# HGRN recurrence reworked to process two 128-row blocks per call in one PSUM bank, with the freed bank given to the projection pool

A Trainium2 kernel in Tile, reviewed for correctness before it was run.

## The reference

~~~python
import jax, jax.numpy as jnp
from jax import lax
import numpy as np
D_MODEL = 1024
BATCH = 1
SEQ = 4096
DEPTH = 1
ATTN_WIDTH = D_MODEL // 2
HGRN_WIDTH = D_MODEL - ATTN_WIDTH
MIX_WIDTH = ATTN_WIDTH + HGRN_WIDTH
ATTN_HEAD_DIM = 64
ATTN_HEADS = ATTN_WIDTH // ATTN_HEAD_DIM
HGRN_EXPAND = 128
HGRN_HEADS = HGRN_WIDTH // HGRN_EXPAND
DILATED_PATTERNS = ((128, 1), (512, 4), (2048, 16))
ATTN_BLOCK = 128
ROPE_THETA = 500000.0
ROPE_DIMS = ATTN_HEAD_DIM // 4
HGRN_CHUNK = 64
NORM_EPS = 1e-6
IN_COLS = 4 * ATTN_WIDTH + 4 * HGRN_WIDTH
kernel_name = "hymba_dilated_attn_hgrn2_hybrid"
def _rmsnorm(x, w):
    xf = x.astype(jnp.float32)
    y = xf * lax.rsqrt(jnp.mean(xf * xf, axis=-1, keepdims=True) + NORM_EPS)
    return (y * w.astype(jnp.float32)).astype(x.dtype)
def _head_rmsnorm(o, w, n_heads):
    b, s, width = o.shape
    oh = o.reshape(b, s, n_heads, width // n_heads)
    oh = oh * lax.rsqrt(jnp.mean(oh * oh, axis=-1, keepdims=True) + NORM_EPS)
    return oh.reshape(b, s, width) * w.astype(jnp.float32)
def _partial_rotary(t, positions):
    half = ROPE_DIMS // 2
    inv_freq = ROPE_THETA ** (-jnp.arange(half, dtype=jnp.float32) * (2.0 / ROPE_DIMS))
    ang = positions.astype(jnp.float32)[..., None] * inv_freq
    cos = jnp.cos(ang)[:, :, None, :]
    sin = jnp.sin(ang)[:, :, None, :]
    t = t.astype(jnp.float32)
    t1, t2, rest = t[..., :half], t[..., half:ROPE_DIMS], t[..., ROPE_DIMS:]
    return jnp.concatenate([t1 * cos - t2 * sin, t2 * cos + t1 * sin, rest], axis=-1)
def _dilated_window_attn(q, k, v, window, dilation):
    b, h, s, e = q.shape
    span = window // dilation
    sub_len = s // dilation
    n_blk = -(-sub_len // ATTN_BLOCK)
    pad = n_blk * ATTN_BLOCK - sub_len
    def to_blocks(t):
        t = t.reshape(b, h, sub_len, dilation, e).transpose(0, 1, 3, 2, 4)
        t = jnp.pad(t, ((0, 0), (0, 0), (0, 0), (0, pad), (0, 0)))
        return t.reshape(b, h, dilation, n_blk, ATTN_BLOCK, e)
    def with_prev(t):
        prev = jnp.concatenate([jnp.zeros_like(t[:, :, :, :1]), t[:, :, :, :-1]], axis=3)
        return jnp.concatenate([prev, t], axis=4)
    qb, kb, vb = to_blocks(q), to_blocks(k), to_blocks(v)
    kw, vw = with_prev(kb), with_prev(vb)
    scores = jnp.einsum('bhrnqe,bhrnke->bhrnqk', qb, kw) * (e ** -0.5)
    qi = jnp.arange(ATTN_BLOCK)[:, None]
    kj = jnp.arange(2 * ATTN_BLOCK)[None, :]
    dist = ATTN_BLOCK + qi - kj
    band = (dist >= 0) & (dist <= span)
    first = (jnp.arange(n_blk) == 0)[:, None, None]
    mask = band[None] & ~(first & (kj < ATTN_BLOCK)[None])
    scores = jnp.where(mask, scores, -jnp.inf)
    m = jnp.max(scores, axis=-1)
    p = jnp.exp(scores - m[..., None])
    l = jnp.sum(p, axis=-1)
    o = jnp.einsum('bhrnqk,bhrnke->bhrnqe', p, vw)
    def from_blocks(t):
        tail = t.shape[5:]
        t = t.reshape(b, h, dilation, n_blk * ATTN_BLOCK, *tail)[:, :, :, :sub_len]
        t = jnp.moveaxis(t, 2, 3)
        return t.reshape(b, h, s, *tail)
    return from_blocks(o), from_blocks(m), from_blocks(l)
def _longnet_mixture(q, k, v):
    outs = [_dilated_window_attn(q, k, v, w, d) for (w, d) in DILATED_PATTERNS]
    m_all = jnp.stack([o[1] for o in outs], axis=0)
    m_top = jnp.max(m_all, axis=0)
    wts = jnp.exp(m_all - m_top)
    num = sum(wts[i][..., None] * outs[i][0] for i in range(len(outs)))
    den = sum(wts[i] * outs[i][2] for i in range(len(outs)))
    return num / den[..., None]
def _hgrn2_chunked(q, k, v, log_f):
    b, h, s, e = q.shape
    ev = v.shape[-1]
    nc = s // HGRN_CHUNK
    rs = lambda t: t.reshape(b, h, nc, HGRN_CHUNK, t.shape[-1])
    q, k, v, log_f = rs(q), rs(k), rs(v), rs(log_f)
    cum = jnp.cumsum(log_f, axis=3)
    last = cum[:, :, :, -1:]
    q_dec = q * jnp.exp(cum)
    k_inv = k * jnp.exp(-cum)
    k_end = k * jnp.exp(last - cum)
    causal = jnp.tril(jnp.ones((HGRN_CHUNK, HGRN_CHUNK), dtype=bool))
    att = jnp.where(causal, jnp.einsum('bhnte,bhnse->bhnts', q_dec, k_inv), 0.0)
    o_intra = jnp.einsum('bhnts,bhnsv->bhntv', att, v)
    chunk_decay = jnp.exp(last[:, :, :, 0])
    def step(state, xs):
        qd, ke, vc, dec = xs
        o = jnp.einsum('bhte,bhev->bhtv', qd, state)
        state = dec[..., None] * state + jnp.einsum('bhte,bhtv->bhev', ke, vc)
        return state, o
    xs = (jnp.moveaxis(q_dec, 2, 0), jnp.moveaxis(k_end, 2, 0),
          jnp.moveaxis(v, 2, 0), jnp.moveaxis(chunk_decay, 2, 0))
    state0 = jnp.zeros((b, h, e, ev), jnp.float32)
    _, o_inter = lax.scan(step, state0, xs)
    o = o_intra + jnp.moveaxis(o_inter, 0, 2)
    return o.reshape(b, h, s, ev)
def setup_inputs(seed: int = 0) -> dict:
    key = jax.random.key(seed)
    ks = jax.random.split(key, 10)
    x = jax.random.normal(ks[0], (BATCH, SEQ, D_MODEL), jnp.float32)
    offset = jax.random.randint(ks[1], (BATCH, 1), 0, 4096, dtype=jnp.int32)
    positions = (offset + jnp.arange(SEQ, dtype=jnp.int32)[None, :]).astype(jnp.int32)
    w_in = jax.random.normal(ks[2], (DEPTH, D_MODEL, IN_COLS), jnp.float32) * D_MODEL ** -0.5
    w_out = jax.random.normal(ks[3], (DEPTH, MIX_WIDTH, D_MODEL), jnp.float32) * MIX_WIDTH ** -0.5
    mix_norm_w = 1.0 + 0.02 * jax.random.normal(ks[4], (DEPTH, D_MODEL), jnp.float32)
    attn_out_norm_w = 1.0 + 0.02 * jax.random.normal(ks[5], (DEPTH, ATTN_WIDTH), jnp.float32)
    hgrn_out_norm_w = 1.0 + 0.02 * jax.random.normal(ks[6], (DEPTH, HGRN_WIDTH), jnp.float32)
    hgrn_lb_raw = 0.1 * jax.random.normal(ks[7], (DEPTH + 1, HGRN_WIDTH), jnp.float32)
    final_norm_w = 1.0 + 0.02 * jax.random.normal(ks[8], (D_MODEL,), jnp.float32)
    return {"x": x, "positions": positions, "w_in": w_in, "w_out": w_out,
            "mix_norm_w": mix_norm_w, "attn_out_norm_w": attn_out_norm_w,
            "hgrn_out_norm_w": hgrn_out_norm_w, "hgrn_lb_raw": hgrn_lb_raw,
            "final_norm_w": final_norm_w}
def reference(x, positions, w_in, w_out, mix_norm_w, attn_out_norm_w,
              hgrn_out_norm_w, hgrn_lb_raw, final_norm_w):
    b, s, _ = x.shape
    f32 = jnp.float32
    lower_bounds = jnp.cumsum(jax.nn.softmax(hgrn_lb_raw.astype(f32), axis=0), axis=0)
    split_at = [ATTN_WIDTH * i for i in range(1, 5)] + \
               [4 * ATTN_WIDTH + HGRN_WIDTH * i for i in range(1, 4)]
    for layer in range(DEPTH):
        hn = _rmsnorm(x, mix_norm_w[layer])
        proj = hn @ w_in[layer]
        aq, ak, av, ag, hq, hf, hi, hg = jnp.split(proj, split_at, axis=-1)
        aq = _partial_rotary(aq.reshape(b, s, ATTN_HEADS, ATTN_HEAD_DIM), positions)
        ak = _partial_rotary(ak.reshape(b, s, ATTN_HEADS, ATTN_HEAD_DIM), positions)
        av = av.reshape(b, s, ATTN_HEADS, ATTN_HEAD_DIM).astype(f32)
        bhse = lambda t: t.transpose(0, 2, 1, 3)
        attn = _longnet_mixture(bhse(aq), bhse(ak), bhse(av))
        attn = attn.transpose(0, 2, 1, 3).reshape(b, s, ATTN_WIDTH)
        lb = lower_bounds[layer]
        f = lb + (1.0 - lb) * jax.nn.sigmoid(hf.astype(f32))
        hkey = 1.0 - f
        hquery = jax.nn.silu(hq.astype(f32))
        hh = lambda t: t.reshape(b, s, HGRN_HEADS, HGRN_EXPAND).transpose(0, 2, 1, 3)
        rec = _hgrn2_chunked(hh(hquery), hh(hkey), hh(hi.astype(f32)), hh(jnp.log(f)))
        rec = rec.transpose(0, 2, 1, 3).reshape(b, s, HGRN_WIDTH)
        y_attn = _head_rmsnorm(attn, attn_out_norm_w[layer], ATTN_HEADS) * jax.nn.silu(ag.astype(f32))
        y_hgrn = _head_rmsnorm(rec, hgrn_out_norm_w[layer], HGRN_HEADS) * jax.nn.silu(hg.astype(f32))
        mixed = jnp.concatenate([y_attn, y_hgrn], axis=-1).astype(x.dtype)
        x = x + mixed @ w_out[layer]
    return _rmsnorm(x, final_norm_w)
_first_inputs = setup_inputs
def setup_inputs(seed=0):
    import zlib
    import numpy as np
    out = dict(_first_inputs(seed))
    spreads = {}
    factors = {}
    for name, (base, spread) in spreads.items():
        noise = np.random.default_rng([zlib.crc32(name.encode()), seed]).standard_normal(out[name].shape)
        drawn = base * np.exp(spread * noise) if base else spread * noise
        out[name] = __import__('jax').numpy.asarray(drawn.astype(out[name].dtype))
    for name, factor in factors.items():
        out[name] = (out[name] * factor).astype(out[name].dtype)
    return out
_narrow_inputs = setup_inputs
def setup_inputs(seed=0):
    out = dict(_narrow_inputs(seed))
    wider = {'mix_norm_w': 3.6,
     'attn_out_norm_w': 8.65,
     'hgrn_out_norm_w': 8.59,
     'hgrn_lb_raw': 12.0,
     'final_norm_w': 3.37}
    for name, times in wider.items():
        mean = out[name].mean()
        out[name] = (mean + times * (out[name] - mean)).astype(out[name].dtype)
    return out
_drawn_inputs = setup_inputs
def setup_inputs(seed=0):
    import zlib
    import numpy as np
    out = dict(_drawn_inputs(seed))
    spreads = {}
    factors = {}
    for name, (base, spread) in spreads.items():
        noise = np.random.default_rng([zlib.crc32(name.encode()), seed]).standard_normal(out[name].shape)
        drawn = base * np.exp(spread * noise) if base else spread * noise
        out[name] = __import__('jax').numpy.asarray(drawn.astype(out[name].dtype))
    for name, factor in factors.items():
        out[name] = (out[name] * factor).astype(out[name].dtype)
    return out
~~~

## The kernel before

This version passed the check below.

Parts that the change does not touch are left out, as marked.

~~~python
from contextlib import ExitStack
import numpy as np
import concourse.bacc as bacc
import concourse.bass as bass
import concourse.tile as tile
from concourse import mybir
from concourse._compat import with_exitstack
from concourse.bass_utils import run_bass_kernel_spmd
F32 = mybir.dt.float32
F32R = mybir.dt.float32r
I32 = mybir.dt.int32
U8 = mybir.dt.uint8
AF = mybir.ActivationFunctionType
ALU = mybir.AluOpType
AX = mybir.AxisListType
PSUM = bass.MemoryType.PSUM
DRAM = bass.MemoryType.DRAM
S = 4096
D = 1024
NB = 32
KT = 8
NH = 8
EPS = 1e-6
NEG = -1e30
TWO_PI = 6.283185307179586
# ... lines 26 to 28 left out
MAGIC = 12582912.0
BIG = 1.0e19
ORDER = ["A0", "A1", "A2", "A3", "H0", "H1", "H2", "H3"]
def cols(t, r, d, j, n, p=slice(None)):
    return t[p].rearrange("p (g r u) -> p r g u", r=d, u=8)[:, r, 16 * j : 16 * (j + n)]
@with_exitstack
def layer(ctx: ExitStack, tc: tile.TileContext, x, xT, xP, pos, w_in, w_out, nw, anw, hnw, lbraw, fnw,
          ident_in, mask_in, trih_in, invf_in, out):
    nc = tc.nc
    V, A, G, T = nc.vector, nc.scalar, nc.gpsimd, nc.tensor
    dma = nc.sync.dma_start
    const = ctx.enter_context(tc.tile_pool(name="const", bufs=1))
    dram = ctx.enter_context(tc.tile_pool(name="scratch", bufs=1, space=DRAM))
    qk_d = [dram.tile([128, 4, S], F32, name=f"qk_d{p}") for p in range(4)]
    v_d = [dram.tile([S, 2, 128], F32, name=f"v_d{p}") for p in range(4)]
    xh_d = [dram.tile([4, 128, 1024], F32, name=f"xh_d{t}") for t in range(NB // 2)]
    sg_d = dram.tile([S, 512], F32, name="sg_d")
    y_d = dram.tile([S, D], F32, name="y_d")
    ml_d = dram.tile([NH, 2, 2, S], F32, name="ml_d")
    omlb_d = dram.tile([1, 512], F32, name="omlb_d")
    rstd_d = dram.tile([1, S], F32, name="rstd_d")
    ident = const.tile([128, 128], F32, name="ident")
    mask = const.tile([128, 3, 256], F32, name="mask")
    caus = const.tile([128, 128], U8, name="caus")
    nwt = const.tile([128, KT], F32, name="nwt")
    nnwt = const.tile([128, KT], F32, name="nnwt")
    mid = ExitStack()
    wp = mid.enter_context(tc.tile_pool(name="wp", bufs=8))
    xp = mid.enter_context(tc.tile_pool(name="xp", bufs=2))
    one = ExitStack()
    p1p = one.enter_context(tc.tile_pool(name="p1p", bufs=2))
    ssq = p1p.tile([128, NB], F32, name="ssq", bufs=1)
    rstd = p1p.tile([128, NB], F32, name="rstd", bufs=1)
    rcos = p1p.tile([128, NB, 16], F32, name="rcos", bufs=1)
    rsin = p1p.tile([128, NB, 16], F32, name="rsin", bufs=1)
    rstdn = const.tile([128, NB], F32, name="rstdn")
    dma(nwt, nw)
    V.tensor_scalar(nnwt, nwt, -1.0, None, op0=ALU.mult)
    def rotary_tables():
        su = p1p.tile([128, 2, 512], F32, name="C", bufs=3).rearrange("p g c -> p (g c)")
# ... lines 69 to 89 left out
    def constants():
        trih = p1p.tile([128, 128], F32, name="trih", tag="gvA", bufs=1)
# ... lines 92 to 94 left out
    def lower_bounds():
        lb = p1p.tile([4, 2, 128], F32, name="lb", tag="sg")
        mx = p1p.tile([4, 128], F32, name="lbm", bufs=1)
# ... lines 98 to 106 left out
    def rsqrt(pool, u, n, scale, eps, tag):
        m = pool.tile([128, n], F32, name=tag + "m")
        V.tensor_scalar(m, u, scale, eps, op0=ALU.mult, op1=ALU.add)
        r = pool.tile([128, n], F32, name=tag + "r")
        A.activation(r, m, AF.Ln)
        A.activation(r, r, AF.Exp, scale=-0.5)
        q = pool.tile([128, n], F32, name=tag + "q")
# ... lines 114 to 118 left out
    def after(i, j):
        tc.add_manual_dep(i.ins, j.ins.name, mybir.DependencyInfo(mybir.DependencyClass.NoSync, mybir.DependencyReason.DATA),
                          reason="order of accumulation groups in a bank")
    def fetch_w(g, k, rp, tag, bufs):
        raw = rp.tile([128, 512], F32, name=tag, bufs=bufs)
        dma(raw, w_in[g, k])
        return raw
    def load_w(g, raws=()):
        for k in range(KT):
            raw = raws[k] if k < len(raws) else fetch_w(g, k, xp, "raw", 3)
            hi = wp.tile([128, 512], F32R, name="whi", bufs=8)
            lo = wp.tile([128, 512], F32R, name="wlo", bufs=8)
# ... lines 131 to 135 left out
    def split_tile(src, lo_eng, pool, tag, bufs):
        t = pool.tile([128, 1024], F32R, name=tag, bufs=bufs)
# ... lines 138 to 143 left out
    def project(X, W):
        ps = ps_t.tile([128, 512], F32, name="att")
        for k in range(KT):
            hi, lo = X[k // 4]
            c = slice((k % 4) * 128, (k % 4 + 1) * 128)
            whi, wlo = W[k]
            T.matmul(ps, hi[:, c], whi, start=(k == 0), stop=False)
            T.matmul(ps, hi[:, c], wlo, start=False, stop=False)
            T.matmul(ps, lo[:, c], whi, start=False, stop=(k == KT - 1))
        return ps
    def load_pair(t, g):
        res = []
        with tc.high_priority():
            for q in range(4):
                if g == 4:
                    raw = xp.tile([128, 512], F32, name="raw", bufs=3)
# ... lines 160 to 162 left out
                else:
                    xs = xp.tile([128, 1024], F32R, name="xs", bufs=5)
                    dma(xs.bitcast(F32), xh_d[t][q])
                res.append(parts(xs))
        return res
    def accumulate(groups):
        first = None
        for k in range(KT):
            for g, (o, pairs) in enumerate(groups):
                for n, (l, r) in enumerate(pairs(k)):
                    m = T.matmul(o, l, r, start=first is None, stop=(k == KT - 1 and g == len(groups) - 1 and n == 2))
                    if first is None:
                        first = m
                    elif k == 0 and n == 0:
                        after(m, first)
    def project_T(X, W):
        ps = ps_p.tile([128, 512], F32, name="proj")
        def pairs(c):
            def f(k):
                xs = slice(k % 2 * 256, k % 2 * 256 + 256)
                (xh, xl), (wh, wl) = X[k // 2], W[k]
                return (wh[:, c], xh[:, xs]), (wh[:, c], xl[:, xs]), (wl[:, c], xh[:, xs])
            return f
        accumulate([(ps[:, 256 * n : 256 * (n + 1)], pairs(slice(128 * n, 128 * (n + 1)))) for n in range(2)])
        return ps
    def project_N(X, W):
        ps = ps_p.tile([128, 512], F32, name="proj")
        def pairs(n):
            def f(k):
                a = k % 2 * 256 + n * 128
                xs, c = slice(a, a + 128), slice(256, 512)
                (xh, xl), (wh, wl) = X[k // 2], W[k]
                return (xh[:, xs], wh[:, c]), (xh[:, xs], wl[:, c]), (xl[:, xs], wh[:, c])
# ... lines 196 to 198 left out
    def row_stats(t):
        s2 = p1p.tile([128, 2, 2], F32, name="s2")
        for i in range(2):
            for h in range(2):
                xr = xp.tile([128, 512], F32, name="raw", bufs=3)
                dma(xr, x[(2 * t + i) * 128 : (2 * t + i + 1) * 128, h * 512 : (h + 1) * 512])
                A.activation(xr, xr, AF.Square, accum_out=s2[:, i, h : h + 1])
        V.tensor_add(ssq[:, 2 * t : 2 * t + 2], s2[:, :, 0], s2[:, :, 1])
        r = rsqrt(p1p, ssq[:, 2 * t : 2 * t + 2], 2, 1.0 / D, EPS, "rs")
# ... lines 208 to 212 left out
    def attn_rows(P, b, C, gv):
        bs = slice(b * 128, (b + 1) * 128)
        t2 = p1p.tile([128, 2, 4, 16], F32, name="rot")
        c = C[:, :, 0:256].rearrange("p g (q e) -> p g q e", q=4)
        for n in range(2):
            sn = rsin[:, b : b + 1, 8 * n : 8 * n + 8].unsqueeze(1).to_broadcast([128, 2, 4, 8])
            V.tensor_mul(t2[:, :, :, 8 * n : 8 * n + 8], c[:, :, :, 8 - 8 * n : 16 - 8 * n], sn)
        c16 = c[:, :, :, 0:16]
        V.tensor_mul(c16, c16, rcos[:, b : b + 1, :].unsqueeze(1).to_broadcast([128, 2, 4, 16]))
        V.tensor_add(c16, c16, t2)
        hl = p1p.tile([128, 2, 2, 128], F32R, name="hl")
# ... lines 224 to 228 left out
        pt_ = ps_x.tile([128, 512], F32, name="tr")
        for g in range(2):
            for q in range(2):
                T.transpose(pt_[:, g * 256 + q * 128 : g * 256 + (q + 1) * 128], C[:, g, q * 128 : (q + 1) * 128], ident)
        st = p1p.tile([128, 2, 4, 128], F32R, name="stk")
        p4 = pt_.rearrange("p (g n c) -> p g n c", g=2, n=2)
        A.activation(st[:, :, 0:2], p4, AF.Copy)
        V.tensor_sub(st[:, :, 2:4], p4, st[:, :, 0:2].bitcast(F32))
        for g in range(2):
            dma(qk_d[2 * P + g][:, :, bs], st[:, g].bitcast(F32))
        e = p1p.tile([128, 2, 128], F32, name="sg")
        A.activation(e, C[:, :, 384:512], AF.Exp, scale=-1.0)
        sigm(e)
        V.tensor_mul(e, e, C[:, :, 384:512])
        V.tensor_mul(e, e, gv)
        dma(sg_d[bs, P * 256 : (P + 1) * 256], e.rearrange("p g c -> p (g c)"))
    hst = {}
    def load_vec(pool, p):
        c = slice(p * 128, (p + 1) * 128)
        v0 = pool.tile([128, 128], F32, name="gv0H", bufs=1)
        dma(v0, hnw[:, c].partition_broadcast(128))
        v1 = pool.tile([128, 2], F32, name="gv1", bufs=2)
        dma(v1[:, 0:1], omlb_d[:, c].rearrange("o c -> c o"))
        V.tensor_scalar(v1[:, 1:2], v1[:, 0:1], -1.0, None, op0=ALU.mult)
        return v0, v1
    def hgrn_gates(t, ps):
        omlb, nomlb = hvec[1][:, 0:1], hvec[1][:, 1:2]
        rb = hp.tile([128, 256], F32, name="hrb", bufs=1)
        dma(rb, rstd_d[:, t * 256 : (t + 1) * 256].partition_broadcast(128))
        z = hp.tile([128, 2, 256], F32, name="hz", bufs=1)
        e = hp.tile([128, 2, 256], F32, name="he", bufs=1)
        V.tensor_tensor(z, ps.rearrange("p (a c) -> p a c", a=2), rb.unsqueeze(1).to_broadcast([128, 2, 256]), op=ALU.mult)
        A.activation(e, z, AF.Exp, scale=-1.0)
        sigm(e)
        G.tensor_tensor(z[:, 1], z[:, 1], e[:, 1], op=ALU.mult)
        cum = hp.tile([128, 256], F32, name="hcum", bufs=1)
        A.activation(cum, e[:, 0], AF.Ln, scale=nomlb, bias=1.0)
        V.tensor_tensor_scan(cum, keep, cum, 0.0, op0=ALU.mult, op1=ALU.add)
        c2 = cum.rearrange("p (n c) -> p n c", n=2)
        V.scalar_tensor_tensor(c2, c2[:, :, 127:128].to_broadcast([128, 2, 128]), -0.5, c2, op0=ALU.mult, op1=ALU.add)
        ea = hp.tile([128, 256], F32, name="hea", bufs=2)
        A.activation(ea, cum, AF.Exp)
        A.activation(cum, cum, AF.Exp, scale=-1.0)
        qd = hp.tile([128, 256], F32, name="hqd", bufs=2)
        G.tensor_tensor(qd, z[:, 1], ea, op=ALU.mult)
        kd = hp.tile([128, 256], F32, name="hkd", bufs=2)
        V.scalar_tensor_tensor(kd, e[:, 0], omlb, cum, op0=ALU.mult, op1=ALU.mult)
        return qd, kd, ea
    def hgrn_values(t, ps):
        n0 = 2 * t % 4
        if n0 == 0:
            hst["gv"] = hp.tile([128, 4, 256], F32, name="hgv", bufs=2)
            hst["ss"] = hp.tile([128, 4], F32, name="hss", bufs=2)
        gv = hst["gv"][:, n0 : n0 + 2]
        for n in range(2):
            b = 2 * t + n
            A.activation(gv[:, n], ps[:, 256 * n : 256 * (n + 1)], AF.Copy, scale=rstdn[:, b : b + 1])
        e = hp.tile([128, 2, 128], F32, name="heg", bufs=1)
        A.activation(e, gv[:, :, 0:128], AF.Exp, scale=-1.0)
        sigm(e)
        G.tensor_tensor(gv[:, :, 0:128], gv[:, :, 0:128], e, op=ALU.mult)
        G.tensor_tensor(gv[:, :, 0:128], gv[:, :, 0:128], hvec[0].unsqueeze(1).to_broadcast([128, 2, 128]), op=ALU.mult)
    def hgrn_block(hh, b, qd, kd, g):
        st = hst
        vo = st["gv"][:, b % 4, 128:256]
        p = ps_h.tile([128, 512], F32, name=f"hp{b % 2 + 1}")
        T.transpose(p[:, 0:128], kd, ident)
        k = hp.tile([128, 128], F32, name="hk", bufs=2)
        A.activation(k, p[:, 0:128], AF.Copy)
        T.matmul(p[0:64, 0:128], kd[:, 0:64], qd, start=True, stop=True)
        T.matmul(p[64:128, 64:128], kd[:, 64:128], qd[:, 64:128], start=True, stop=True)
        att = atts[b % 2]
        V.copy_predicated(att, caus, p[:, 0:128])
        kv = T.matmul(p[:, 128:256], k, vo, start=True, stop=True)
        po = p[:, 256:384]
        o1 = T.matmul(po, att, vo, start=True, stop=(b == 0))
        after(o1, kv)
        if b > 0:
            sp = hp.tile([128, 128], F32, name="hs", bufs=2)
            V.tensor_scalar(sp, st["R"], st["g"], g, op0=ALU.mult, op1=ALU.mult)
            T.matmul(po, qd, sp, start=False, stop=True)
        R = hp.tile([128, 128], F32, name="hR", bufs=2)
        if b > 0:
            V.tensor_add(R, p[:, 128:256], sp)
        else:
            V.tensor_copy(R, p[:, 128:256])
        st["R"], st["g"] = R, g
        A.activation(vo, po, AF.Copy)
        A.activation(p[:, 384:512], vo, AF.Square, accum_out=st["ss"][:, b % 4 : b % 4 + 1])
        if b % 4 == 3:
            r = rsqrt(hp, st["ss"], 4, 1.0 / 128, EPS, "hr")
            gv = st["gv"]
            for i in range(4):
                V.scalar_tensor_tensor(gv[:, i, 128:256], gv[:, i, 128:256], r[:, i : i + 1], gv[:, i, 0:128],
                                       op0=ALU.mult, op1=ALU.mult)
            b0 = b - 3
            yv = y_d[b0 * 128 : (b0 + 4) * 128, 512 + hh * 128 : 512 + (hh + 1) * 128].rearrange("(i r u) c -> i u r c", r=16, u=8)
            for i in range(4):
                dma(yv[i], gv[:, i, 128:256])
    def load_qk(h, c0, n):
        cs = slice(c0, c0 + n)
        qk = qk_d[h // 2][64 * (h % 2) : 64 * (h % 2) + 64]
        for t, u0, u1 in ((KH, 1, 1), (KL, 3, 3), (QS, 0, 2)):
            dma(t[0:64, cs].bitcast(F32), qk[:, u0, cs])
            dma(t[64:128, cs].bitcast(F32), qk[:, u1, cs])
    def queries(d, r, j0):
        if d == 1:
            return QS[:, 128 * j0 : 128 * (j0 + 4)]
        q = tp.tile([128, 512], F32R, name="qc", bufs=2)
        if d == 16:
            v = QS.rearrange("p (g r u) -> p r g u", r=16, u=8)[:, r : r + 2]
            G.tensor_copy(q.rearrange("p (r g u) -> p r g u", r=2, u=8), v)
        else:
            G.tensor_copy(q.rearrange("p (g u) -> p g u", u=8), cols(QS, r, d, j0, 4))
        return q
    def score(h, d, r, j0, q, ml, loc):
        ps = ps_t.tile([128, 512], F32, name="att")
        pt = tp.tile([128, 512], F32, name="pt", bufs=5)
        off = 0
        parts = []
        for j in (j0, j0 + 1):
            nk = 2 if j else 1
            o = ps[:, off : off + 128 * nk]
            ks = (r, d, j - nk + 1, nk)
            T.matmul(o, q[:, j % 2 * 128 : (j % 2 + 1) * 128], cols(KH, *ks), start=True, stop=False)
            T.matmul(o, q[:, j % 2 * 128 : (j % 2 + 1) * 128], cols(KL, *ks), start=False, stop=True)
            parts.append((j, nk, o, off))
            off += 128 * nk
        for j, nk, o, off in parts:
            if d == 1:
                m, l = ml[:, 0, j, 2:3], ml[:, 1, j, 2:3]
            else:
                c = j * d + r
                m, l = ml[:, 0, c : c + 1], ml[:, 1, c : c + 1]
            p_ = pt[:, off : off + 128 * nk]
            V.tensor_tensor_reduce(out=p_, in0=o, in1=mask[:, (1, 4, 16).index(d), 256 - 128 * nk : 256], scale=-0.125, scalar=3e38,
                                   op0=ALU.add, op1=ALU.min, accum_out=m)
            A.activation(p_, p_, AF.Exp, scale=-1.0, bias=m, accum_out=l)
            for k in range(nk):
                loc[(j - nk + 1 + k, j)] = pt[:, off + 128 * k : off + 128 * (k + 1)]
    def flip(d, j0, nb, loc):
        units = [(k, q) for k in (j0, j0 + 1) for q in (k, k + 1) if q < nb]
        w = 128 * len(units)
        ps = ps_t.tile([128, 512], F32, name="att")
        for n, u in enumerate(units):
            T.transpose(ps[:, n * 128 : (n + 1) * 128], loc[u], ident)
        ph = tp.tile([128, 512], F32R, name="ph", bufs=4)
        pl = tp.tile([128, 512], F32R, name="pl", bufs=4)
        A.activation(ph[:, :w], ps[:, :w], AF.Copy)
        V.tensor_sub(pl[:, :w], ps[:, :w], ph[:, :w].bitcast(F32))
        return {u: (ph, pl, n * 128) for n, u in enumerate(units)}
    def weigh(seq, out):
        po = ps_o.tile([128, 512], F32, name="po")
        steps = [(v, pp[:, o : o + 128 * n], c, n) for (v, (ph, pl, o), c, n) in seq for pp in (ph, pl)]
        for s, (v, rh, c, n) in enumerate(steps):
            T.matmul(po[:, 128 * c : 128 * (c + n)], v, rh, start=(s == 0), stop=(s == len(steps) - 1))
        return po
    def other(po, o, c=slice(0, 512)):
        t = tp.tile([128, 512], F32, name="pot", bufs=2)
        A.activation(t[o : o + 64, c], po[64 - o : 128 - o, c], AF.Copy)
        return t[o : o + 64, c]
    def exchange(h, di, ml, nat):
        d = (16, 4)[di]
        md = ml_d[h, di]
        ps = ps_t.tile([64, 128], F32, name="att")
        T.transpose(ps, ml.rearrange("i q c -> i (q c)"), ident)
        mt = tp.tile([64, 128], F32, name="mt", tag="mr", bufs=1)
        V.tensor_copy(mt, ps)
        for q in range(2):
            if d == 16:
                mv = md[q].rearrange("(j g r u) -> j r g u", g=16, r=d, u=8)
                for j in range(2):
                    dma(mv[j], mt[32 * q + 16 * j : 32 * q + 16 * (j + 1)].rearrange("r (g u) -> r g u", u=8))
            else:
                mv = md[q].rearrange("(j g r u) -> r j g u", g=16, r=d, u=8)
                for r in range(d):
                    dma(mv[r], mt[32 * q + r : 32 * (q + 1) : d].rearrange("j (g u) -> j g u", u=8))
        mr = tp.tile([32, 2, 128], F32, name="mr", tag="mr", bufs=1)
        dma(mr, md.rearrange("q (b i) -> b q i", i=128))
        return mr
    def arrive(di, mr, nat):
        ps = ps_t.tile([128, 2, 32], F32, name="att")
        for q in range(2):
            T.transpose(ps[:, q], mr[:, q], ident[0:32, 0:32])
        V.tensor_copy(nat[:, :, :, di], ps)
    def head(h):
        p, i = h // 2, h % 2
        nat = tp.tile([128, 2, NB, 3], F32, name="nat", bufs=2)
        pend = []
        for di, d in enumerate((16, 4, 1)):
            nb = NB // d
            sv = v_d[p].rearrange("(j g r u) q c -> r j g u q c", g=16, r=d, u=8)
            ml = nat if d == 1 else tp.tile([128, 2, NB], F32, name="ml", bufs=1)
            loc = {}
            ready = []
            for r in range(d):
                loc[r] = {}
                for j in range(0, nb, 2):
                    ready.append(("s", r, j))
            flips = [(r, j, min(j + 2, nb - 2)) for r in range(d) for j in range(0, nb, 2)]
            fl, carry, grp = {}, None, []
            vh = None
            for n in range(len(ready) + 2):
                if n < len(ready):
# ... lines 433 to 438 left out
                while flips and flips[0][0] * (nb // 2) + flips[0][2] // 2 <= done:
                    r, j, _ = flips.pop(0)
                    first = (j % 4 == 0) if d != 16 else (r % 2 == 0)
                    if first:
                        vh = tp.tile([128, 4, 128], F32R, name="vh", bufs=3)
# ... lines 444 to 446 left out
                        elif d == 4:
                            for n2 in range(4):
                                dma(vh[:, n2].bitcast(F32), sv[r, j + n2, :, :, i, :])
                        else:
                            dma(vh.bitcast(F32), v_d[p][j * 128 : (j + 4) * 128, i, :].rearrange("(j p) c -> p j c", p=128))
                        fl = {}
# ... lines 453 to 457 left out
                    if d == 16:
                        r0 = r - 1
                        seq = [(vh[:, 2 * n2], fl[(r0 + n2, 0, 0)], 2 * n2, 2) for n2 in range(2)]
                        seq += [(vh[:, 2 * n2 + 1], fl[(r0 + n2, 1, 1)], 2 * n2 + 1, 1) for n2 in range(2)]
                        po = weigh(seq, None)
                        pv = po.rearrange("p (r g u) -> p r g u", r=2, u=8)
                        V.tensor_tensor(OA[0:64].rearrange("p (g r u) -> p r g u", r=16, u=8)[:, r0 : r0 + 2],
                                        pv[0:64], other(po, 0).rearrange("p (r g u) -> p r g u", r=2, u=8), op=ALU.add)
                        yield 1.0
                        continue
# ... lines 468 to 483 left out
                    if g % 2 == 0:
                        o1 = tp.tile([128, 512], F32, name="o1", bufs=2)
# ... lines 486 to 499 left out
    def finish(h, b0, o1, nat):
        bs = slice(b0 * 128, (b0 + 8) * 128)
        sg = tp.tile([128, 8, 64], F32, name="sgt", bufs=1)
        dma(sg, sg_d[bs, 64 * h : 64 * h + 64].rearrange("(i p) c -> p i c", p=128))
        nm, ls = nat[:, 0, b0 : b0 + 8], nat[:, 1, b0 : b0 + 8]
        top = tp.tile([128, 8], F32, name="top", bufs=1)
        V.tensor_reduce(top, nm, axis=AX.X, op=ALU.min)
        wt = tp.tile([128, 8, 3], F32, name="wt", bufs=1)
        V.tensor_sub(wt, top.unsqueeze(2).to_broadcast([128, 8, 3]), nm)
        A.activation(wt, wt, AF.Exp)
        dw = tp.tile([128, 8, 3], F32, name="dw", bufs=1)
        V.tensor_mul(dw, wt, ls)
        den = tp.tile([128, 8], F32, name="den", bufs=1)
        V.reduce_sum(den, dw, axis=AX.X)
        V.tensor_mul(den, den, den)
        pr = tp.tile([128, 8, 3, 64], F32, name="pr", bufs=1)
        for u in range(4):
            ps = ps_t.tile([128, 2, 3, 64], F32, name="att")
# ... lines 518 to 530 left out
        ss = tp.tile([128, 8], F32, name="nss", bufs=1)
# ... lines 532 to 538 left out
    HEAD_COST = 48 * 2 + 24 + 4 * 4.5
    def attention():
# ... lines 541 to 543 left out
        for h in range(NH):
            yield from head(h)
    def take(budget):
        while budget > 0 and queue:
            c = next(queue[0], None)
# ... lines 549 to 554 left out
    ps_m = psq.enter_context(tc.tile_pool(name="ps_m", bufs=5, space=PSUM))
    ps_x = psq.enter_context(tc.tile_pool(name="ps_x", bufs=3, space=PSUM))
    w1 = one.enter_context(tc.tile_pool(name="w1", bufs=20))
    def plain_w(P, j):
        res = []
        for k in range(4):
            raw = fetch_w(2 * P, 4 * j + k, xp, "raw", 3)
            hi = wp.tile([128, 512], F32R, name="whi", bufs=8)
            lo = wp.tile([128, 512], F32R, name="wlo", bufs=8)
            s = nwt[:, 4 * j + k : 4 * j + k + 1]
            A.activation(hi, raw, AF.Copy, scale=s)
            V.scalar_tensor_tensor(lo, raw, s, hi.bitcast(F32), op0=ALU.mult, op1=ALU.subtract)
            res.append((hi, lo))
        return res
    def summed_w(P, W):
        W.update({n: [None] * 4 for n in ("T1", "T2", "T3", "T4", "B22")})
        for k in range(4):
            B = []
            for j in range(2):
                tag, shape, bufs, dt = ("stk", [128, 2, 4, 128], 2, F32R) if 2 * k + j in (3, 4) else ("C", [128, 2, 512], 3, F32)
                r = p1p.tile(shape, dt, name=tag, bufs=bufs)
                if dt == F32R:
                    r = r.rearrange("p n q c -> p n (q c)").bitcast(F32)
                s = nwt[:, 4 * j + k : 4 * j + k + 1]
                for n in range(2):
                    dma(r[:, n], w_in[2 * P + n, 4 * j + k])
                    A.activation(r[:, n], r[:, n], AF.Copy, scale=s)
                B += [r[:, 0], r[:, 1]]
            b11, b12, b21, b22 = B
# ... lines 584 to 587 left out
            t2 = p1p.tile([128, 512], F32, name="tmp", bufs=2)
# ... lines 589 to 595 left out
    def load_unit(t, then=None):
        a, X = {}, {}
        for i, j in ((0, 0), (1, 0), (1, 1), (0, 1)):
            a[i, j] = p1p.tile([128, 512], F32, name="xr", bufs=5)
            dma(a[i, j], xT[2 * t + i, :, j * 512 : (j + 1) * 512])
        def split(name, src, eng):
            X[name] = parts(split_tile(src, eng, *((p1p, "ss", 3) if name in ("S2", "S3", "S4") else (xp, "xs", 5))))
        split("A11", a[0, 0], V)
        if then:
            then()
        s1 = p1p.tile([128, 512], F32, name="tmp", bufs=2)
        G.tensor_tensor(s1, a[1, 1], a[1, 0], op=ALU.add)
        s2 = p1p.tile([128, 512], F32, name="tmp", bufs=2)
# ... lines 609 to 617 left out
        return X
    def half(ps, X, W, start=True):
        for k in range(4):
            c = slice(k * 128, (k + 1) * 128)
            (hi, lo), (whi, wlo) = X, W[k]
            T.matmul(ps, hi[:, c], whi, start=start and k == 0, stop=False, skip_group_check=not start)
            T.matmul(ps, hi[:, c], wlo, start=False, stop=False, skip_group_check=not start)
            T.matmul(ps, lo[:, c], whi, start=False, stop=(k == 3), skip_group_check=not start)
    def plain_products(t, X, W, C0, third=True):
        pa = ps_m.tile([128, 512], F32, name="m")
        half(pa, X["A11"], W["B11"])
        u2 = p1p.tile([128, 512], F32, name="u2", bufs=2)
        A.activation(u2, pa, AF.Copy)
        pe = None
        if third:
            pe = ps_m.tile([128, 512], F32, name="m")
            half(pe, X["S4"], W["B22"])
        half(pa, X["A12"], W["B21"], start=False)
        A.activation(C0[:, 0], pa, AF.Copy, scale=rstd[:, 2 * t : 2 * t + 1])
        return u2, pe
    def unit_rows(P, t, X, W, gv, C0, begun):
        u2, pe = begun
        b0, b1 = 2 * t, 2 * t + 1
        C1 = p1p.tile([128, 2, 512], F32, name="C", bufs=3)
        if pe is None:
            pe = ps_m.tile([128, 512], F32, name="m")
            half(pe, X["S4"], W["B22"])
        pb = ps_m.tile([128, 512], F32, name="m")
        half(pb, X["S2"], W["T2"])
        V.tensor_tensor(u2, pb, u2, op=ALU.add)
        pc = ps_m.tile([128, 512], F32, name="m")
        half(pc, X["S1"], W["T1"])
        u4 = p1p.tile([128, 512], F32, name="u4", bufs=1)
        V.tensor_tensor(u4, pc, u2, op=ALU.add)
        V.tensor_tensor(C0[:, 1], pe, u4, op=ALU.add)
        A.activation(C0[:, 1], C0[:, 1], AF.Copy, scale=rstd[:, b0 : b0 + 1])
        pd = ps_m.tile([128, 512], F32, name="m")
        half(pd, X["S3"], W["T3"])
        V.tensor_tensor(C1[:, 1], pd, u4, op=ALU.add)
        half(pd, X["A22"], W["T4"], start=False)
        V.tensor_tensor(C1[:, 0], pd, u2, op=ALU.add)
        A.activation(C1, C1, AF.Copy, scale=rstd[:, b1 : b1 + 1])
        attn_rows(P, b0, C0, gv)
        attn_rows(P, b1, C1, gv)
    def row_tile():
        return p1p.tile([128, 2, 512], F32, name="C", bufs=3)
    rotary_tables()
    W = {"B11": plain_w(0, 0)}
# ... lines 666 to 668 left out
    X = load_unit(0, tables_done)
# ... lines 670 to 672 left out
    for P in range(2):
        if P:
            W = {"B11": plain_w(1, 0), "B21": plain_w(1, 1)}
            summed_w(1, W)
        gv = p1p.tile([128, 2, 128], F32, name="gvA", bufs=1)
        dma(gv, anw[:, P * 256 : (P + 1) * 256].rearrange("o (g c) -> o g c", g=2).partition_broadcast(128))
        early = None
        for t in range(NB // 2):
            if not P and t != 1:
                row_stats(t)
            if early:
                C0, begun = early
                early = None
            else:
                C0 = row_tile()
                begun = plain_products(t, X, W, C0)
            Xn = load_unit((t + 1) % (NB // 2)) if (P, t) != (1, NB // 2 - 1) else None
            if (P, t) == (0, 0):
                row_stats(1)
                C0n = row_tile()
                early = C0n, plain_products(1, Xn, W, C0n, third=False)
            unit_rows(P, t, X, W, gv, C0, begun)
            X = Xn
            if (P, t) == (0, 3):
                lower_bounds()
            if (P, t) == (1, 2):
                pr_ = ps_x.tile([128, 512], F32, name="tr")
                T.transpose(pr_[0:32, 0:128], rstd, ident)
                rr = p1p.tile([32, 128], F32, name="rr", bufs=1)
                V.tensor_copy(rr.rearrange("b (u r) -> b r u", r=16), pr_[0:32, 0:128].rearrange("b (r u) -> b r u", u=8))
                T.transpose(pr_[:, 128:160], rr, ident[0:32, 0:32])
                V.tensor_copy(rstdn, pr_[:, 128:160])
                dma(rstd_d.rearrange("o (b p) -> (o b) p", p=128), rr)
    one.close()
    psq.close()
    ps_p = ctx.enter_context(tc.tile_pool(name="ps_p", bufs=1, space=PSUM))
    ps_t = ctx.enter_context(tc.tile_pool(name="ps_t", bufs=4, space=PSUM))
    ps_o = ctx.enter_context(tc.tile_pool(name="ps_o", bufs=1, space=PSUM))
    ps_h = ctx.enter_context(tc.tile_pool(name="ps_h", bufs=1, space=PSUM))
    two = ExitStack()
    big = two.enter_context(tc.tile_pool(name="big", bufs=1))
    tp = two.enter_context(tc.tile_pool(name="tp", bufs=2))
    QS = big.tile([128, S], F32R, name="QS")
    KH = big.tile([128, S], F32R, name="KH")
    KL = big.tile([128, S], F32R, name="KL")
    OA = big.tile([128, S], F32, name="OA")
    queue = [attention()]
    rate = NH * HEAD_COST / (4 * NB - 20)
    left = 0.0
    three = ExitStack()
    hp = three.enter_context(tc.tile_pool(name="hp", bufs=1))
    atts = []
    for i in range(2):
        t = hp.tile([128, 128], F32, name=f"att{i}", bufs=1)
        V.memset(t, 0.0)
        atts.append(t)
    keep = hp.tile([128, 256], F32, name="keep", bufs=1)
    V.memset(keep, 1.0)
    V.memset(keep[:, 0:256:128], 0.0)
    X = load_pair(0, 4)
    W = list(load_w(4))
    for _ in range(4):
        next(queue[0])
    for g in range(4, 8):
        hvec = load_vec(hp, g - 4)
        for t in range(NB // 2):
            qd, kd, ea = hgrn_gates(t, project_T(X, W))
            hgrn_values(t, project_N(X, W))
            if (g, t) != (7, NB // 2 - 1):
                X = load_pair((t + 1) % (NB // 2), g + (t + 1) // (NB // 2))
            for n in range(2):
                c = slice(128 * n, 128 * (n + 1))
                hgrn_block(g - 4, 2 * t + n, qd[:, c], kd[:, c], ea[:, 128 * n + 127 : 128 * n + 128])
                left = take(left + rate)
        if g < 7:
            W = list(load_w(g + 1))
    def fetch_wo(n, k, rp, tag, bufs):
        raw = rp.tile([128, 512], F32, name=tag, bufs=bufs)
        dma(raw, w_out[k * 128 : (k + 1) * 128, n * 512 : (n + 1) * 512])
        return raw
    def split_wo(raw, hi, lo):
        A.activation(hi, raw, AF.Copy)
        V.tensor_sub(lo, raw, hi.bitcast(F32))
        return hi, lo
    def load_y(b):
        res = []
        for hf in range(2):
            yt = xp.tile([128, 512], F32, name="raw", bufs=3)
            dma(yt, y_d[b * 128 : (b + 1) * 128, hf * 512 : (hf + 1) * 512])
            pt_ = ps_h.tile([128, 512], F32, name=f"hp{hf + 1}")
            for k in range(4):
                c = slice(k * 128, (k + 1) * 128)
                T.transpose(pt_[:, c], yt[:, c], ident)
            res.append(parts(split_tile(pt_, V, xp, "xs", 5)))
        return res
    WO = [[], []]
    for k in range(KT):
        raw = fetch_wo(0, k, xp, "raw", 3)
        WO[0].append(split_wo(raw, wp.tile([128, 512], F32R, name="whi", bufs=8), wp.tile([128, 512], F32R, name="wlo", bufs=8)))
    three.close()
    fp = two.enter_context(tc.tile_pool(name="fp", bufs=2))
    raws = [fetch_wo(1, k, fp, "woraw", 4) for k in range(4)]
    fnwt = fp.tile([128, D], F32, name="fnwt", bufs=1)
    dma(fnwt, fnw.partition_broadcast(128))
    take(10 ** 9)
    Y = [load_y(0), load_y(1)]
    ps0 = [project(Y[0], WO[0]), project(Y[1], WO[0])]
    w1hi = big.tile([128, S], F32R, name="w1hi", tag="QS")
    w1lo = big.tile([128, S], F32R, name="w1lo", tag="KH")
    xr4 = big.tile([128, S], F32, name="xr4", tag="KL")
    for k in range(KT):
        raw = raws[k] if k < 4 else fetch_wo(1, k, fp, "woraw", 4)
        c = slice(k * 512, (k + 1) * 512)
        WO[1].append(split_wo(raw, w1hi[:, c], w1lo[:, c]))
    xrs = {}
    def residual(b, n, ps):
        if b not in xrs:
            xrs[b] = xr4[:, b % 4 * D : (b % 4 + 1) * D]
            dma(xrs[b], x[b * 128 : (b + 1) * 128, :])
        cn = slice(n * 512, (n + 1) * 512)
        V.tensor_add(xrs[b][:, cn], ps, xrs[b][:, cn])
    def final_norm(b):
        xr = xrs.pop(b)
        ss = fp.tile([128, 2], F32, name="fss")
        for n in range(2):
            sq = fp.tile([128, 512], F32, name="fsq")
            A.activation(sq, xr[:, n * 512 : (n + 1) * 512], AF.Square, accum_out=ss[:, n : n + 1])
        V.tensor_add(ss[:, 0:1], ss[:, 0:1], ss[:, 1:2])
        r = rsqrt(fp, ss[:, 0:1], 1, 1.0 / D, EPS, "fr")
        V.scalar_tensor_tensor(xr, xr, r, fnwt, op0=ALU.mult, op1=ALU.mult)
        dma(out[b * 128 : (b + 1) * 128, :].rearrange("(u r) c -> r u c", r=16), xr)
    for b in range(2):
# ... lines 805 to 809 left out
    for b in range(2, NB):
        Yb, Yn = Yn, load_y(b + 1) if b + 1 < NB else None
        for n in range(2):
            residual(b, n, project(Yb, WO[n]))
# ... lines 814 to 816 left out
def kernel(x, positions, w_in, w_out, mix_norm_w, attn_out_norm_w, hgrn_out_norm_w, hgrn_lb_raw, final_norm_w):
# ... lines 818 to 822 left out
    for name in ORDER:
        p = int(name[1])
        if name[0] == "A":
            for t in range(4):
                idx.append(np.arange(128) + 512 * t + 128 * p)
        else:
            for t in (1, 0, 3, 2):
                idx.append(np.arange(128) + 2048 + 512 * t + 128 * p)
    idx = np.concatenate(idx)
    w = np.ascontiguousarray(w_in[0][:, idx].reshape(KT, 128, 8, 512).transpose(2, 0, 1, 3))
    i = np.arange(128)
    ms = []
    for m in (16, 4, 1):
        n = m * (i // (8 * m) * 8 + i % 8) + i // 8 % m
        for lower in (False, True):
            ms.append(np.where((n[:, None] >= n[None, :]) if lower else (n[:, None] <= n[None, :]), 0.0, NEG).astype(f))
    arrays = {
        "x": xc,
# ... lines 841 to 851 left out
        "mask_in": np.concatenate(ms, axis=1).reshape(128, 3, 256),
        "trih_in": ((i[:, None] <= i[None, :]) - 0.5).astype(f),
        "invf_in": np.tile((f(500000.0) ** (-np.arange(8, dtype=f) * f(0.125))).astype(f), (128, 1)),
    }
    nc = bacc.Bacc("TRN2", target_bir_lowering=False, num_devices=1)
    args = [nc.dram_tensor(n, a.shape, mybir.dt.from_np(a.dtype), kind="ExternalInput").ap() for n, a in arrays.items()]
    o = nc.dram_tensor("out", (S, D), F32, kind="ExternalOutput").ap()
    with tile.TileContext(nc, schedule_with_timeline_sim=True) as tc:
        layer(tc, *args, o)
    r = run_bass_kernel_spmd(nc, [arrays], core_ids=[0])
    return r.results[0]["out"].reshape(1, S, D)
~~~

## The change

The change merges two calls of `hgrn_block` into one `hgrn_pair`, so that transposes, the PSUM copy, the causal select and the output copy each cover both 128-row blocks of a projection unit. Both blocks share one PSUM bank: columns 0:256 hold transposes, then scores, then outputs, and 256:512 hold the two key-value products. The freed bank goes to `ps_p`, so projections are double-buffered and `load_y` takes its transposes there. The carried state is scaled with one per-partition multiply per block.

~~~diff
--- before.py
+++ after.py
@@ -287,42 +287,56 @@
         A.activation(e, gv[:, :, 0:128], AF.Exp, scale=-1.0)
         sigm(e)
         G.tensor_tensor(gv[:, :, 0:128], gv[:, :, 0:128], e, op=ALU.mult)
         G.tensor_tensor(gv[:, :, 0:128], gv[:, :, 0:128], hvec[0].unsqueeze(1).to_broadcast([128, 2, 128]), op=ALU.mult)
-    def hgrn_block(hh, b, qd, kd, g):
-        st = hst
-        vo = st["gv"][:, b % 4, 128:256]
-        p = ps_h.tile([128, 512], F32, name=f"hp{b % 2 + 1}")
-        T.transpose(p[:, 0:128], kd, ident)
-        k = hp.tile([128, 128], F32, name="hk", bufs=2)
-        A.activation(k, p[:, 0:128], AF.Copy)
-        T.matmul(p[0:64, 0:128], kd[:, 0:64], qd, start=True, stop=True)
-        T.matmul(p[64:128, 64:128], kd[:, 64:128], qd[:, 64:128], start=True, stop=True)
-        att = atts[b % 2]
-        V.copy_predicated(att, caus, p[:, 0:128])
-        kv = T.matmul(p[:, 128:256], k, vo, start=True, stop=True)
-        po = p[:, 256:384]
-        o1 = T.matmul(po, att, vo, start=True, stop=(b == 0))
-        after(o1, kv)
-        if b > 0:
-            sp = hp.tile([128, 128], F32, name="hs", bufs=2)
-            V.tensor_scalar(sp, st["R"], st["g"], g, op0=ALU.mult, op1=ALU.mult)
-            T.matmul(po, qd, sp, start=False, stop=True)
-        R = hp.tile([128, 128], F32, name="hR", bufs=2)
-        if b > 0:
-            V.tensor_add(R, p[:, 128:256], sp)
-        else:
-            V.tensor_copy(R, p[:, 128:256])
-        st["R"], st["g"] = R, g
-        A.activation(vo, po, AF.Copy)
-        A.activation(p[:, 384:512], vo, AF.Square, accum_out=st["ss"][:, b % 4 : b % 4 + 1])
-        if b % 4 == 3:
+    def hgrn_pair(hh, t, qd, kd, ea):
+        st, n0 = hst, 2 * t % 4
+        p = ps_h.tile([128, 512], F32, name="hp1")
+        both = [slice(128 * n, 128 * (n + 1)) for n in range(2)]
+        vo = [st["gv"][:, n0 + n, 128:256] for n in range(2)]
+        for c in both:
+            T.transpose(p[:, c], kd[:, c], ident)
+        k = hp.tile([128, 256], F32, name="hk", bufs=1)
+        A.activation(k, p[:, 0:256], AF.Copy)
+        for c in both:
+            T.matmul(p[0:64, c], kd[:, c.start : c.start + 64], qd[:, c], start=True, stop=True)
+        for c in both:
+            T.matmul(p[64:128, c.start + 64 : c.stop], kd[:, c.start + 64 : c.stop], qd[:, c.start + 64 : c.stop],
+                     start=True, stop=True)
+        V.copy_predicated(att.rearrange("p (n c) -> p n c", n=2), caus.unsqueeze(1).to_broadcast([128, 2, 128]),
+                          p[:, 0:256].rearrange("p (n c) -> p n c", n=2))
+        last = None
+        for n, c in enumerate(both):
+            last = T.matmul(p[:, 256 + 128 * n : 384 + 128 * n], k[:, c], vo[n], start=True, stop=True)
+        for n, c in enumerate(both):
+            b = 2 * t + n
+            if b:
+                sp = hp.tile([128, 128], F32, name="hs", bufs=2)
+                V.tensor_scalar(sp, st["R"], st["g"], None, op0=ALU.mult)
+            m = T.matmul(p[:, c], att[:, c], vo[n], start=True, stop=(b == 0))
+            after(m, last)
+            last = m
+            if b:
+                last = T.matmul(p[:, c], qd[:, c], sp, start=False, stop=True)
+                after(last, m)
+            R = hp.tile([128, 128], F32, name="hR", bufs=2)
+            kv = p[:, 256 + 128 * n : 384 + 128 * n]
+            if b:
+                V.tensor_add(R, kv, sp)
+            else:
+                V.tensor_copy(R, kv)
+            st["R"], st["g"] = R, ea[:, c.stop - 1 : c.stop]
+        vo2 = st["gv"][:, n0 : n0 + 2, 128:256]
+        A.activation(vo2, p[:, 0:256].rearrange("p (n c) -> p n c", n=2), AF.Copy)
+        for n in range(2):
+            A.activation(k[:, 0:128], vo[n], AF.Square, accum_out=st["ss"][:, n0 + n : n0 + n + 1])
+        if n0 == 2:
             r = rsqrt(hp, st["ss"], 4, 1.0 / 128, EPS, "hr")
             gv = st["gv"]
             for i in range(4):
                 V.scalar_tensor_tensor(gv[:, i, 128:256], gv[:, i, 128:256], r[:, i : i + 1], gv[:, i, 0:128],
                                        op0=ALU.mult, op1=ALU.mult)
-            b0 = b - 3
+            b0 = 2 * t - 2
             yv = y_d[b0 * 128 : (b0 + 4) * 128, 512 + hh * 128 : 512 + (hh + 1) * 128].rearrange("(i r u) c -> i u r c", r=16, u=8)
             for i in range(4):
                 dma(yv[i], gv[:, i, 128:256])
     def load_qk(h, c0, n):
@@ -704,9 +718,9 @@
                 V.tensor_copy(rstdn, pr_[:, 128:160])
                 dma(rstd_d.rearrange("o (b p) -> (o b) p", p=128), rr)
     one.close()
     psq.close()
-    ps_p = ctx.enter_context(tc.tile_pool(name="ps_p", bufs=1, space=PSUM))
+    ps_p = ctx.enter_context(tc.tile_pool(name="ps_p", bufs=2, space=PSUM))
     ps_t = ctx.enter_context(tc.tile_pool(name="ps_t", bufs=4, space=PSUM))
     ps_o = ctx.enter_context(tc.tile_pool(name="ps_o", bufs=1, space=PSUM))
     ps_h = ctx.enter_context(tc.tile_pool(name="ps_h", bufs=1, space=PSUM))
     two = ExitStack()
@@ -720,13 +734,10 @@
     rate = NH * HEAD_COST / (4 * NB - 20)
     left = 0.0
     three = ExitStack()
     hp = three.enter_context(tc.tile_pool(name="hp", bufs=1))
-    atts = []
-    for i in range(2):
-        t = hp.tile([128, 128], F32, name=f"att{i}", bufs=1)
-        V.memset(t, 0.0)
-        atts.append(t)
+    att = hp.tile([128, 256], F32, name="att", bufs=1)
+    V.memset(att, 0.0)
     keep = hp.tile([128, 256], F32, name="keep", bufs=1)
     V.memset(keep, 1.0)
     V.memset(keep[:, 0:256:128], 0.0)
     X = load_pair(0, 4)
@@ -739,12 +750,11 @@
             qd, kd, ea = hgrn_gates(t, project_T(X, W))
             hgrn_values(t, project_N(X, W))
             if (g, t) != (7, NB // 2 - 1):
                 X = load_pair((t + 1) % (NB // 2), g + (t + 1) // (NB // 2))
-            for n in range(2):
-                c = slice(128 * n, 128 * (n + 1))
-                hgrn_block(g - 4, 2 * t + n, qd[:, c], kd[:, c], ea[:, 128 * n + 127 : 128 * n + 128])
-                left = take(left + rate)
+            left = take(left + rate)
+            hgrn_pair(g - 4, t, qd, kd, ea)
+            left = take(left + rate)
         if g < 7:
             W = list(load_w(g + 1))
     def fetch_wo(n, k, rp, tag, bufs):
         raw = rp.tile([128, 512], F32, name=tag, bufs=bufs)
@@ -758,9 +768,9 @@
         res = []
         for hf in range(2):
             yt = xp.tile([128, 512], F32, name="raw", bufs=3)
             dma(yt, y_d[b * 128 : (b + 1) * 128, hf * 512 : (hf + 1) * 512])
-            pt_ = ps_h.tile([128, 512], F32, name=f"hp{hf + 1}")
+            pt_ = ps_p.tile([128, 512], F32, name="proj")
             for k in range(4):
                 c = slice(k * 128, (k + 1) * 128)
                 T.transpose(pt_[:, c], yt[:, c], ident)
             res.append(parts(split_tile(pt_, V, xp, "xs", 5)))
~~~

## The check

The check is the build for the chip, then a run in the instruction-level simulator with its race detector on. The run must end, and the outputs must be finite and agree with the reference within bounds. The ways it can end:

A. it passes
B. a data race: two accesses to the same memory (SBUF, PSUM or DRAM) that nothing orders, a PSUM bank conflict among them
C. a semaphore race: a wait that different increments can meet, or an increment or clear that is not ordered with a wait and can change what the wait sees
D. deadlock or hang: instructions wait on each other for ever, whether the build finds the cycle, the simulator stops, or the run times out
E. NaN or inf turns up in an output or on the way
F. wrong values: finite, but they differ from the reference by more than the check allows
G. a read of memory that was never written or still holds another tile's data, or an access out of bounds
H. the build refuses the kernel: no space, an operand or instruction that the hardware rules do not allow, or a check of the builder such as low-precision accumulation
I. the chip stops the program with an error

## The review, before the run

**Recurrence algebra (least trusted).** `hgrn_gates` is not touched by the diff. It recentres the cumulative log decay of each block: `c2[:, :, 127:128]...-0.5, c2`. Write L for a block's total log decay and g = exp(L/2), which is column 127 of `ea`.

- `qd` = q·exp(cum − L/2), and `kd` = k·exp(L/2 − cum).
- With kv = kdᵀv, the true state is S = g²·S_prev + g·kv.
- Holding S as g·R gives R = kv + g·S_prev = kv + g·g_prev·R_prev. The inter-block output is qd @ (g·g_prev·R_prev).

The old code computed exactly this: `V.tensor_scalar(sp, st["R"], st["g"], g, op0=ALU.mult, op1=ALU.mult)`. The new line is `V.tensor_scalar(sp, st["R"], st["g"], None, op0=ALU.mult)`. It applies only g_prev, because `st["g"]` is the previous block's `ea[:, c.stop - 1 : c.stop]`. No other line supplies the current block's g. Every block except the first of each head therefore has an inter-block term too large by exp(−L/2) per channel, and the state update is wrong as well.

**Size of the error.**
- `hgrn_lb_raw` has standard deviation 0.1·12 = 1.2, so lb is the sigmoid of a difference with deviation about 1.7.
- About 10% of channels, some 12 per head, have lb < 0.1.
- hf is about N(0,1). At lb = 0.1 the mean log f is about −0.66, so L ≈ −85. As lb goes to 0 it is −0.81, so L ≈ −103, with a spread of about 6 between blocks.
- The factor exp(−L/2) is then e^42 to e^51, and higher in the worst blocks. S_prev and q are of order one.

The early rows of a block therefore hold outputs around e^45 to e^53, which are finite in fp32. The next step is `A.activation(k[:, 0:128], vo[n], AF.Square, accum_out=...)`. A square overflows above about e^44.4, and the 128-term sum already overflows at an rms near e^42. So `st["ss"]` becomes inf.

In `rsqrt`, Ln gives inf and `Exp(scale=-0.5)` gives 0. The visible `q` tile suggests a Newton refinement in the omitted lines; multiplying `m` by `r` there gives inf·0 = NaN. That would pass through `y_d` and the output projection into `out`.

The score matmuls show that decays of this size are expected. They skip the quadrant of late keys against early queries, where the exponent would reach about 100.

**PSUM accumulation in the shared bank.** Per the Trainium skill's PSUM page, a `first_mm` matmul clears written-bits over the whole bank for its quadrants, but not data. Transposes, scores and both kv products are each closed by a single matmul. `after(m, last)` puts block 0's output group behind the second kv, and block 1's group behind the end of block 0's. `after(last, m)` orders each pair. No group is cleared while open. Safe.

**Unwritten PSUM.** `p[64:128, c.start : c.start + 64]` still holds transpose data when `copy_predicated` reads it. The mask rejects it, as before. `att` is zeroed once. Safe.

**Bank count.** Before: 1+4+1+2 = 8. After: `ps_p` 2, `ps_t` 4, `ps_o` 1, `ps_h` 1 = 8. `load_y` uses `proj` after the HGRN loop. Safe.

**SBUF and slots.**
- `hk` is [128,256]×1 instead of [128,128]×2, and `att` replaces two half-size tiles, so the size is unchanged.
- `ea` has 2 buffers: the previous unit's column is last read in pair t, before gates t+1 are emitted.
- `hR` and `hs` with 2 buffers release in program order.
- Squares go into `k` after the kv matmuls have read it, a dependency Tile tracks.

**Overwriting v.** `vo2` is written after all four reads of `vo`, and Tile tracks this. Safe.

**Indices.** `n0 == 2` with `b0 = 2 * t - 2` matches the old `b - 3`. `ss` columns are `n0 + n`. There are still two `take` calls per unit. Safe.

**Operands.** The broadcast uint8 mask and the 3-D views in `copy_predicated` have matching [128,2,128] shapes. Small build risk.

Chances: A 2%, B 1%, C 0.5%, D 1%, E 76%, F 16%, G 1%, H 2%, I 0.5%.
Forecast: E

## The result

The version produced NaN or inf.

~~~text
NonfiniteError: dt.float32@hgv_7349_set+384:[[1024, 128], [1, 128]]_acted has 599 nonfinite elements, 3.656005859375%
~~~

## The repair

A later version passed the same check. Against the failing version:

~~~diff
--- before.py
+++ after.py
@@ -305,19 +305,19 @@
         V.copy_predicated(att.rearrange("p (n c) -> p n c", n=2), caus.unsqueeze(1).to_broadcast([128, 2, 128]),
                           p[:, 0:256].rearrange("p (n c) -> p n c", n=2))
         last = None
         for n, c in enumerate(both):
             last = T.matmul(p[:, 256 + 128 * n : 384 + 128 * n], k[:, c], vo[n], start=True, stop=True)
         for n, c in enumerate(both):
             b = 2 * t + n
             if b:
                 sp = hp.tile([128, 128], F32, name="hs", bufs=2)
-                V.tensor_scalar(sp, st["R"], st["g"], None, op0=ALU.mult)
+                V.tensor_scalar(sp, st["R"], st["g"], ea[:, c.stop - 1 : c.stop], op0=ALU.mult, op1=ALU.mult)
             m = T.matmul(p[:, c], att[:, c], vo[n], start=True, stop=(b == 0))
             after(m, last)
             last = m
             if b:
                 last = T.matmul(p[:, c], qd[:, c], sp, start=False, stop=True)
                 after(last, m)
             R = hp.tile([128, 128], F32, name="hR", bufs=2)
             kv = p[:, 256 + 128 * n : 384 + 128 * n]
             if b:
~~~

## Why

**The fault.** The carried state is scaled by one decay factor where two are needed. The failing line is `V.tensor_scalar(sp, st["R"], st["g"], None, op0=ALU.mult)`. The old `hgrn_block` had `V.tensor_scalar(sp, st["R"], st["g"], g, op0=ALU.mult, op1=ALU.mult)`, with `g` the current block's factor. In `hgrn_pair` the current block's factor first appears in `st["R"], st["g"] = R, ea[:, c.stop - 1 : c.stop]`, after `sp` has been used. So `sp` carries only the previous block's factor.

**Why the factor is needed.** `hgrn_gates` subtracts half of each block's total log decay L from `cum`. As a result `qd` is q·exp(cum − L/2), `kd` carries exp(L/2 − cum), and column 127 of `ea` is g = exp(L/2). The true inter-block output is q·exp(cum)·S_prev, with exp(cum) at most 1. In `T.matmul(p[:, c], qd[:, c], sp, ...)` the factor exp(−L/2) inside `qd` must be cancelled by g inside `sp`. Without g, it stays. Storing the state as S = g·R also needs R = kv + g·g_prev·R_prev, so `V.tensor_add(R, kv, sp)` receives the wrong state too.

**Arithmetic.** With the widened `hgrn_lb_raw`, roughly a tenth of the channels have a lower bound under 0.1. There L is around −85 to −103 per block, and exp(−L/2) is around e^42 to e^51. These values fit in fp32, but their squares do not once the value passes about e^44.4, which is 1.8e19.

**The message.** `hgv` is [128, 4, 256], so a row is 1024 elements. Offset 384 is 256 + 128, which is slot 1, columns 128:256. The pattern `[[1024, 128], [1, 128]]` is one block's 128 columns. That fits `A.activation(k[:, 0:128], vo[n], AF.Square, ...)` with `n0 == 0` and n = 1. The preceding Copy into `vo2` covers two blocks, so its pattern would not be one block's 128 columns. The suffix `_acted` fits an activation result.

The Copy was not the instruction reported, so its values were very likely finite and the squaring overflowed. The count 599 is about 4.7 rows' worth of 128. This fits the growth being largest at the start of a block, where `cum` is near zero, although the message gives no positions.

Slot 1 is also where the first faulty block falls. Block 0 of a head has no `sp`, and block 1 is the first that uses it. The offset and pattern in the message would be the same for any block with b % 4 equal to 1.

**The repair.** One line changes: the second scalar becomes `ea[:, c.stop - 1 : c.stop]` with `op1=ALU.mult`. This restores g·g_prev·R_prev in both uses of `sp`. It cures the fault rather than silencing the check: the Square stays, and the outputs are compared with the reference in the same check, which the later version passed. The shared bank, the `after` edges, the single `att`, the squares written into `k` and the larger `ps_p` are unchanged in the passing version, so none of them caused the failure.

**Not settled.** The evidence does not give the head or trip of the failing instruction. It does not show the actual pre-square values or whether a given input would have stayed finite and failed on values instead.

## On a chip

Yes. The missing factor is plain arithmetic in the kernel, so a chip would compute the same wrong state and oversized outputs. The Trainium skill's ScalarE page gives fp32 internal compute, so squares of this size cannot be held there either; the page also has out-of-range inputs clamped or saturated per function, so whether the chip's Square gives inf or a large finite value is not known from this case. What would reach `out` was not run on a chip.

## The review in hindsight

The review was right, in both the cause and the letter. The deciding step was to write out the recentred recurrence from the untouched `hgrn_gates` and to compare the old and new `tensor_scalar` lines: "No other line supplies the current block's g."

What separated E from F was the estimate of L from the widened `hgrn_lb_raw`, set against the fp32 range of a square. The review named `A.activation(k[:, 0:128], vo[n], AF.Square, accum_out=...)` as the place of overflow, and the message's access pattern fits that instruction.

Its further path, an infinite `st["ss"]` and then inf·0 in `rsqrt`, was not shown by the run, since the reported failure came earlier. The review offered the inf·0 step as a suggestion from omitted lines.

## What to carry to other kernels

When two calls are merged and a parameter disappears from the signature, find every use of it in the old body and check that each has a counterpart in the new one at the same point in the order. In a recurrence whose operands are recentred by half the decay, write out which factor cancels which. A dropped factor can leave an exponential that was always meant to cancel. To tell wrong values from overflow, put the real input spread through the exponent and then through any square that follows.
